# A change to a kernel

A Trainium2 kernel in raw Bass. Each change is traced through the code before it is run; then its result is given, and at the end why.

## The inputs

From the reference program:

~~~python
D_MODEL = 2048
BATCH = 1
SEQ = 256
DEPTH = 2
N_HEADS = 32
HEAD_DIM = 64
SWA_KV_HEADS = 4
SWA_WINDOW = 128
Q_BLOCK = 128
NSA_KV_HEADS = 4
CMP_LEN = 32
CMP_STRIDE = 16
CMP_HIDDEN = 512
SEL_LEN = 64
SEL_TOPK = 16
NSA_WINDOW = 512
D_FF = 5632
CONV_WIDTH = 3
RMS_EPS = 1e-6
MASK_VALUE = -1e30
FORCE_VALUE = 1e30
N_MIXERS = 2
N_SWA_LAYERS = (DEPTH + 1) // 2
N_NSA_LAYERS = DEPTH // 2
SWA_IN = N_HEADS * HEAD_DIM + 2 * SWA_KV_HEADS * HEAD_DIM
NSA_IN = N_HEADS * HEAD_DIM + 6 * NSA_KV_HEADS * HEAD_DIM + 3 * N_HEADS
F32 = jnp.float32
kernel_name = 'hybrid_swa_sink_nsa_convffn'
_drawn_inputs = setup_inputs
def setup_inputs(seed: int = 0) -> dict:
    key = jax.random.key(seed)
    ks = iter(jax.random.split(key, 32))
    def rnd(shape, scale):
        return jax.random.normal(next(ks), shape, jnp.float32) * scale
    HD = N_HEADS * HEAD_DIM
    return {
        'x': rnd((BATCH, SEQ, D_MODEL), 1.0),
        'norm_g': 1.0 + rnd((DEPTH, 4, D_MODEL), 0.02),
        'swa_w_in': rnd((N_SWA_LAYERS, D_MODEL, SWA_IN), D_MODEL ** -0.5),
        'swa_b_in': rnd((N_SWA_LAYERS, SWA_IN), 0.02),
        'swa_sinks': rnd((N_SWA_LAYERS, N_HEADS), 0.5),
        'swa_w_o': rnd((N_SWA_LAYERS, HD, D_MODEL), HD ** -0.5),
        'swa_b_o': rnd((N_SWA_LAYERS, D_MODEL), 0.02),
        'nsa_w_in': rnd((N_NSA_LAYERS, D_MODEL, NSA_IN), D_MODEL ** -0.5),
        'nsa_cmp_pe': rnd((N_NSA_LAYERS, 2, CMP_LEN, HEAD_DIM), 0.1),
        'nsa_cmp_w1': rnd((N_NSA_LAYERS, 2, CMP_LEN * HEAD_DIM, CMP_HIDDEN), (CMP_LEN * HEAD_DIM) ** -0.5),
        'nsa_cmp_b1': rnd((N_NSA_LAYERS, 2, CMP_HIDDEN), 0.02),
        'nsa_cmp_w2': rnd((N_NSA_LAYERS, 2, CMP_HIDDEN, HEAD_DIM), CMP_HIDDEN ** -0.5),
        'nsa_cmp_b2': rnd((N_NSA_LAYERS, 2, HEAD_DIM), 0.02),
        'nsa_w_o': rnd((N_NSA_LAYERS, HD, D_MODEL), HD ** -0.5),
        'ffn_w_gate': rnd((DEPTH, D_MODEL, D_FF), D_MODEL ** -0.5),
        'ffn_w_up': rnd((DEPTH, D_MODEL, D_FF), D_MODEL ** -0.5),
        'ffn_conv_w': rnd((DEPTH, CONV_WIDTH, D_FF), CONV_WIDTH ** -0.5),
        'ffn_conv_b': rnd((DEPTH, D_FF), 0.02),
        'ffn_w_down': rnd((DEPTH, D_FF, D_MODEL), D_FF ** -0.5),
    }
def setup_inputs(seed=0):
    import zlib
    import numpy as np
    out = dict(_drawn_inputs(seed))
    spreads = {}
    factors = {'nsa_cmp_b1': 6.862, 'nsa_cmp_b2': 4.131, 'ffn_conv_b': 3.557}
    for name, (base, spread) in spreads.items():
        noise = np.random.default_rng([zlib.crc32(name.encode()), seed]).standard_normal(out[name].shape)
        drawn = base * np.exp(spread * noise) if base else spread * noise
        out[name] = jnp.asarray(drawn.astype(out[name].dtype))
    for name, factor in factors.items():
        out[name] = (out[name] * factor).astype(out[name].dtype)
    return out
~~~

## The kernel

This version passes the check below. Parts that the changes do not touch are left out, as marked.

~~~python
from contextlib import ExitStack
import numpy as np
import concourse.bass as bass
from concourse import mybir
F32 = mybir.dt.float32
F32R = mybir.dt.float32r
ALU = mybir.AluOpType
ACT = mybir.ActivationFunctionType
P = 128
S = 256
D = 2048
F = 5632
HD = 64
NH = 32
GROUPS = 4
HPG = NH // GROUPS
KT = D // P
FT = F // P
UNIT = 512
UT = UNIT // P
NF = F // UNIT
CK = 2
CW = CK * UNIT
RING = 4
CH = KT // CK
CHF = FT // CK
WINDOW = 128
# ... lines 28 to 30 left out
FAR = 1e30
NO_KEY = 1e20
CAUSAL = S // 2 * 3
TT = S // P
KV0, Q0, O0, FF0, DN0 = 0, 1, 5, 9, 31
KC1, KS1, KW1, WK1, WV1, Q1, O1, FF1, DN1 = 35, 36, 37, 38, 39, 40, 44, 48, 70
UNITS = 74
LAG = 3
def first_chunk(u):
    longer = min(max(u - DN0, 0), 4) + min(max(u - DN1, 0), 4)
    return CH * u + (CHF - CH) * longer
# ... lines 42 to 53 left out
def build_program(nc, x, gains, stream, b_in, b_o, sinks, conv, pe, b1, w2, b2k, b2v, w_gates, out):
    with ExitStack() as ctx:
        def sb(name, shape, dt=F32, c=ctx):
            return c.enter_context(nc.sbuf_tensor(name, [P] + shape if isinstance(shape, list) else shape, dt))
        def sem(name):
            return ctx.enter_context(nc.semaphore(name))
        sets = [ctx.enter_context(nc.psum_tensor(f"set{i}", [P, UT, 512], F32)) for i in range(2)]
# ... lines 61 to 67 stand in the diff
        xT = sb("xT", [KT, S])
        half = sb("half", [2, UT, S])
        ones = sb("ones", [P])
        ident = sb("ident", [P])
        root = sb("root", [S])
        rnorm = sb("rnorm", [S])
        g_sb = sb("g_sb", [8, KT])
# ... lines 75 to 79 left out
        neg_sinks = sb("neg_sinks", [NH])
        b1_sb = sb("b1_sb", [2, UT])
        b2k_sb = sb("b2k_sb", [1])
# ... lines 83 to 96 stand in the diff
            hid = sb("hid", [FT, 2 * S], F32R, c)
# ... lines 98 to 103 stand in the diff
            with ExitStack() as c2:
                wg_split = sb("wg_split", [KT, 2, 96], F32R, c2)
                blocks = [sb(f"blocks{i}", [KT, 2, GROUPS * NC], F32R, c2) for i in range(2)]
                kc_raw = sb("kc_raw", [2, 2, S], F32, c2)
            sb("hold_o", [KT * 2 * S], F32R, c)
            with ExitStack() as c2:
                qg = sb("qg", [UT, S], F32, c2)
# ... lines 111 to 113 left out
            k_raw = sb("k_raw", [2, 2, S], F32, c)
            v_raw = sb("v_raw", [2, 2, S], F32, c)
# ... lines 116 to 123 left out
            gates = sb("gates", [TT, 96], F32, c)
# ... lines 125 to 128 left out
            bias = sb("bias", [HPG, CAUSAL], F32, c)
# ... lines 130 to 134 left out
            with ExitStack() as c2:
                wg_raw = sb("wg_raw", [KT, 96], F32, c2)
            sb("hold_s", [(4 + LAG) * CAUSAL], F32, c)
            neg_max = sb("neg_max", [2, TT], F32, c)
            sums = sb("sums", [2, TT], F32, c)
# ... lines 140 to 145 stand in the diff
            w2v_sb = sb("w2v_sb", [UT, HD], F32, c)
# ... lines 147 to 153 stand in the diff
        hf_ready, h_hi_ready, h_ready = sem("hf_ready"), sem("h_hi_ready"), sem("h_ready")
        y_sq_ready, sq_sum_ready, y_scaled = sem("y_sq_ready"), sem("sq_sum_ready"), sem("y_scaled")
        k_dup_ready, v_turned, v_ready = sem("k_dup_ready"), sem("v_turned"), sem("v_ready")
        staged, bias_ready = sem("staged"), sem("bias_ready")
        scores_ready, scores_read, exp_ready = sem("scores_ready"), sem("scores_read"), sem("exp_ready")
        total_ready, recip_ready, probs_ready = sem("total_ready"), sem("recip_ready"), sem("probs_ready")
        probs_turned, turned_copied = sem("probs_turned"), sem("turned_copied")
        o_ready, o_hi_ready, o_read = sem("o_ready"), sem("o_hi_ready"), sem("o_read")
        cw_ready, conv_step, gate_ready = sem("cw_ready"), sem("conv_step"), sem("gate_ready")
        hid_f, hid_hi, hid_ready = sem("hid_f"), sem("hid_hi"), sem("hid_ready")
        block_built, block_hi, block_ready = sem("block_built"), sem("block_hi"), sem("block_ready")
# ... lines 165 to 170 stand in the diff
        def items_before(layer, g=0):
            return (0 if layer == 0 else GROUPS * HPG) + g * len(attention_items(layer))
# ... lines 173 to 178 left out
        def set_of(u):
            if u in (KV0, KC1, KW1, WV1):
                return 1
            if Q0 <= u <= O0 or Q1 <= u <= O1 or u in (KS1, WK1):
                return 0
            base = next(b for b in (DN1, FF1, O1, DN0, FF0, O0) if u >= b)
            return (u - base) % 2
# ... lines 186 to 189 left out
            return None
        print("left", nc.sbuf_bytes_remaining)
# ... lines 192 to 198 stand in the diff
            with sp.Fori(0, CHUNKS // RING - 1) as n:
                for s in range(RING):
                    sp.wait_ge(lo_ready, n * RING + (s + 1))
                    sp.dma_start(raw[:, s, :], turns[n + 1, s]).then_inc(raw_in[s], 16)
# ... lines 203 to 207 left out
        def _(pool):
# ... lines 209 to 295 left out
        def _(pe):
            mm = nc.tensor.matmul
            def chunk(c, last_c, g, slot, u, rhs, width, kt0, at, tile_before=None):
                w = width
                for t in range(UT):
# ... lines 301 to 307 left out
                    for j in range(CK):
# ... lines 309 to 315 left out
                        if final:
                            low()
                            last = high()
                        else:
                            high()
                            last = low()
                last.then_inc(chunk_used, 1)
            def unit(u, source, lp=None, width=S, waits=None, tile_before=None, after_chunk=None):
                n = CHF if source is hid else CH
                v = before_in_set(u)
                more_g, more_e = (lp[0] * lp[1], lp[0] * lp[2]) if lp else (0, 0)
                at = None if v is None else more_e + (UT * v + 1)
                for c in range(n):
                    g0 = first_chunk(u) + c
                    if waits:
                        waits(c)
                    chunk(c, n - 1, more_g + g0, g0 % RING, u, lambda kt: source[:, kt, :], width, CK * c, at,
# ... lines 333 to 352 stand in the diff
                items = attention_items(layer)
                ib = items_before(layer) + g * len(items)
# ... lines 355 to 418 left out
            def after_q0(layer):
                def after(c):
# ... lines 421 to 435 left out
                    for g in range(GROUPS):
                        o = ps_o[0:NC, g * HD:(g + 1) * HD]
                        for t in range(UT):
                            mm(o, cmp_h[:, 1, t, g * NC:(g + 1) * NC], w2v_sb[:, t, :], start=t == 0, stop=False)
# ... lines 440 to 445 stand in the diff
                            lo = hs[:, kt, S + tt * P:S + (tt + 1) * P]
                            mm(o, lo, wg_split[:, kt, 0, :], start=kt == 0, stop=False)
                            mm(o, hi, wg_split[:, kt, 1, :], start=False, stop=False)
                            ins = mm(o, hi, wg_split[:, kt, 0, :], start=False, stop=kt == KT - 1)
                    ins.then_inc(gate_dot, 1)
# ... lines 451 to 463 stand in the diff
                unit(q0, hs, after_chunk=after_q0(layer))
                if layer == 1:
                    pe.wait_ge(kc_ready, 1)
                    pe.wait_ge(vc_ready, 1)
                    pe.wait_ge(gate_exp, 1)
# ... lines 469 to 476 left out
                g = GROUPS - 1
                unit(o0, os_, waits=o_waits, tile_before=attention(layer, UT * (q0 + g + 1), g, True))
# ... lines 479 to 489 stand in the diff
                    elif c == 0:
                        pe.wait_ge(hid_ready, NF * layer + NF - 2)
# ... lines 492 to 500 left out
        def _(act):
            A = nc.scalar.activation
# ... lines 503 to 511 left out
            def split(g0, more=0, turn=0):
                slot = g0 % RING
                act.wait_ge(raw_in[slot], turn + 16 * (g0 // RING + 1))
                if g0 >= RING:
                    act.wait_ge(chunk_used, more + (g0 - RING + 1))
                A(whi[:, slot, :], raw[:, slot, :], ACT.Copy).then_inc(hi_ready, 1)
            def loop_terms(lp):
                return (lp[0] * lp[1], lp[0] * (lp[1] // RING * 16), lp[0] * lp[2]) if lp else (0, 0, 0)
            def unit_first_half(u, lp=None, bias_of=None, scale=1.0, width=S):
                more, _, more_e = loop_terms(lp)
                n = CHF if (DN0 <= u < DN0 + 4 or u >= DN1) else CH
                act.wait_ge(chunk_used, more + (first_chunk(u) + n))
                st = set_of(u)
                if bias_of is None:
                    if scale == 1.0:
                        A(half[:, st, :, 0:width], sets[st][:, :, 0:width], ACT.Copy).then_inc(half_ready, UT)
                    else:
                        for t in range(UT):
                            A(half[:, st, t, :], sets[st][:, t, 0:S], ACT.Copy, scale=scale).then_inc(half_ready, 1)
                else:
# ... lines 532 to 565 stand in the diff
                    st = set_of(u)
# ... lines 567 to 575 stand in the diff
                ib = items_before(layer) + g * len(items)
                pairs = 16 * layer + 4 * g
# ... lines 578 to 615 left out
            def attention_unit(u, evac, step, lp=None):
                more, turn, _ = loop_terms(lp)
                g0 = first_chunk(u)
                for tile in range(CH * UT):
                    step(tile)
                    if tile >= UT and tile % UT == 0:
                        split(g0 + RING + tile // UT - 1, more, turn)
                evac()
                split(g0 + CH + RING - 1, more, turn)
            for g in range(RING):
                split(g)
# ... lines 627 to 649 stand in the diff
                            act.wait_ge(evacuated, UT * (u + 1))
                            A(cmp_h[:, n], cmp_z[:], ACT.Gelu_apprx_tanh).then_inc(cmp_h_ready, 1)
                        unit(u, evac)
                def after_values():
# ... lines 654 to 657 left out
                    for w in range(2):
                        act.wait_ge(v_turned, 2 + w)
                        A(v_nat[:, w].rearrange("p a b -> p (a b)"), sets[1][:, w, :], ACT.Copy).then_inc(v_ready, 1)
                    act.wait_ge(kc_done, 1)
# ... lines 662 to 672 stand in the diff
                        u, lp, scale=-HD ** -0.5, bias_of=lambda t: b_q[:, bass.ds(lp[0] * UT + (UT + t), 1)])
                if layer == 0:
# ... lines 675 to 682 left out
                bias_of = (lambda k: lambda t: b_o_sb[:, k * UT + t:k * UT + t + 1]) if layer == 0 else lambda k: None
                base = 8 * layer
# ... lines 685 to 696 stand in the diff
                    act.wait_ge(conv_step, f * 3 + (3 * NF * layer + 3))
                    A(gate[:], gate[:], ACT.Silu).then_inc(gate_ready, 1)
                    for c in range(CH, CH + RING - 1):
                        split(g0 + c, more, turn)
                    unit_first_half(ff + 1, lp)
# ... lines 702 to 707 stand in the diff
                        for k in range(2):
                            unit(dn + k, y_evac(dn + k, base + 4, k, lp), lp)
# ... lines 710 to 716 stand in the diff
            dve.wait_ge(const_in, 16 * N_CONST)
            V.tensor_scalar(b_q[:], b_in_sb[:, 0:16], -HD ** -0.5, None, ALU.mult).then_inc(o_read, 1)
            V.tensor_scalar(neg_sinks[:], sinks_sb[:], -1.0, None, ALU.mult).then_inc(prepared, 1)
            def split(g0, more=0):
                slot = g0 % RING
                dve.wait_ge(hi_ready, more + (g0 + 1))
                V.tensor_tensor(wlo[:, slot, :], raw[:, slot, :], whi[:, slot, :].bitcast(F32),
# ... lines 724 to 735 stand in the diff
                    split(g0 + n + RING - 1, more)
            def add_halves(u, dst, lp=None, scale=None, width=S):
                _, more_e = loop_terms(lp)
                st = set_of(u)
                for t in range(UT):
                    dve.wait_ge(half_ready, more_e + (UT * u + t + 1))
                    b, h = sets[st][:, t, width:2 * width], half[:, st, t, 0:width]
                    if scale is None:
                        ins = V.tensor_tensor(dst(t), h, b, ALU.add)
                    else:
                        ins = V.scalar_tensor_tensor(dst(t), b, scale, h, ALU.mult, ALU.add)
                    ins.then_inc(evacuated, 1)
            def finish_norm(k):
# ... lines 749 to 756 stand in the diff
                                                     g_sb[:, gain, q * 4 + t:q * 4 + t + 1], rnorm[:], ALU.mult, ALU.mult)
                    ins.then_inc(hf_ready, 1)
                def low(q):
                    dve.wait_ge(h_hi_ready, 4 * n + q + 1)
                    V.tensor_tensor(hs[:, q * 4:(q + 1) * 4, S:2 * S], half[:, q % 2],
                                    hs[:, q * 4:(q + 1) * 4, 0:S].bitcast(F32), ALU.subtract).then_inc(h_ready, 1)
                scaled(0)
                scaled(1)
                for q in range(4):
                    low(q)
# ... lines 767 to 773 stand in the diff
                        kt = q * 4 + t
                        ins = V.scalar_tensor_tensor(y[:, kt, :], y[:, kt, :], g_sb[:, gain, kt:kt + 1], rnorm[:],
                                                     ALU.mult, ALU.mult)
# ... lines 777 to 783 stand in the diff
                    add_halves(u, lambda t: y[:, bass.ds(i * (per * UT) + (k * UT + t), 1), :].rearrange("p a b -> p (a b)"), lp)
# ... lines 785 to 796 stand in the diff
                ib = items_before(layer) + g * len(items)
                at = attention_slots(layer, last)
# ... lines 799 to 857 left out
            def attention_unit(u, evac, step, lp=None):
                more, _ = loop_terms(lp)
                g0 = first_chunk(u)
                for tile in range(CH * UT):
                    step(tile)
                    if tile >= UT and tile % UT == 1:
                        split(g0 + RING + tile // UT - 1, more)
                evac()
                split(g0 + CH + RING - 1, more)
# ... lines 867 to 881 left out
            for g in range(RING):
                split(g)
# ... lines 884 to 905 stand in the diff
                                        ALU.subtract).then_inc(block_ready, 1)
# ... lines 907 to 912 stand in the diff
                            for t in range(UT):
                                dve.wait_ge(half_ready, UT * (u + 1))
                                if n and t == 0:
                                    dve.wait_ge(cmp_h_ready, 1)
                                st = set_of(u)
                                V.scalar_tensor_tensor(cmp_z[:, t, :], sets[st][:, t, w:2 * w], b1_sb[:, n, t:t + 1],
                                                       half[:, st, t, 0:w], ALU.add, ALU.add).then_inc(evacuated, 1)
# ... lines 920 to 953 stand in the diff
                                              ALU.mult, ALU.add)
                    ins.then_inc(conv_step, 1)
# ... lines 956 to 961 left out
                    g0 = first_chunk(ff + 1)
                    for c in range(RING, CH + RING - 1):
                        split(g0 + c, more)
                    up = gate_in
# ... lines 966 to 978 stand in the diff
                        lp = (i, 2 * CHF, 2 * UT)
                        for k in range(2):
                            unit(dn + k, y_evac(dn + k, base + 4, k, lp), lp)
                else:
# ... lines 983 to 991 stand in the diff
    a = {k: np.asarray(v) for k, v in a.items()}
    def chunks(w):
# ... lines 994 to 1000 left out
    for layer in range(2):
# ... lines 1002 to 1036 left out
~~~

## The check

Each version is built for the chip and then run in the instruction-level simulator with its race detector on. The run must end, and the outputs must be finite and agree with the reference within bounds. A version can fail by a data race, a semaphore race, a deadlock, NaN or inf, wrong values, a read of memory that it has not written, or a refusal by the build. The simulator fills memory that was never written with NaN and refuses most reads of bytes that still belong to an earlier tile. The race detector takes semaphore waits and drains, with what follows from them, as order. Queue order serves between TensorE's matmuls and transposes, except in the row-tile case below; on another engine it does not order a compute instruction's write after an earlier compute instruction's read, whatever the distance. It also counts as data races, when nothing orders them, two engines on one PSUM bank and 32-partition quadrant, reads included; two matmuls from different row tiles of one tiling mode into one bank and quadrant; and two Pool instructions in which different Q7 cores both read or both write the same 16 partitions, the cores being counted from each operand's start partition. A wait on an engine's compute instruction covers its earlier compute instructions. Most reads of SBUF or PSUM bytes last written under another tensor's name are refused, padding included.

## Change 1, to the kernel above

~~~diff
--- before.py
+++ after.py
@@ -61,7 +61,8 @@
         ps_scores = [sets[1][:, 0, :], sets[1][:, 1, :]]
         ps_turned = sets[1][:, 2, :]
         ps_o = sets[1][:, 3, :]
-        ps_mean = [sets[0][:, 0, 0:S], sets[0][:, 1, 0:S]]
+        ps_mean = sets[0][:, 0, 0:S]
+        ps_mean_x = [sets[1][:, 1, 0:S] if n % 2 else sets[0][:, 1, 0:S] for n in range(4)]
         raw = sb("raw", [RING, CW])
         whi = sb("whi", [RING, CW], F32R)
         wlo = sb("wlo", [RING, CW], F32R)
@@ -83,14 +84,12 @@
         b2v_sb = sb("b2v_sb", [HD])
         pe_sb = sb("pe_sb", [2, CMP_LEN])
         eps = sb("eps", [1])
+        spare = sb("spare", [1])
         with ExitStack() as c:
             hs = sb("hs", [KT, 2 * S], F32R, c)
         with ExitStack() as c:
+            sb("under_y", [KT, S], F32, c)
             y = sb("y", [KT, S], F32, c)
-            squares = sb("squares", [2, UT, S], F32, c)
-            sq_sum = sb("sq_sum", [UT, S], F32, c)
-            pad = sb("pad", [UT, S], F32, c)
-            del pad
         hold = ctx.enter_context(nc.sbuf_tensor("hold_h", [P, KT * 2 * S], F32R))
         del hold
         with ExitStack() as c:
@@ -98,6 +97,10 @@
             gate_in = sb("gate_in", [UT, S + 2], F32, c)
             gate = sb("gate", [UT, S], F32, c)
             cw = sb("cw", [UT, 4], F32, c)
+        with ExitStack() as c:
+            sb("under_squares", [FT, 2 * S], F32, c)
+            squares = sb("squares", [UT, S], F32, c)
+            sq_sum = sb("sq_sum", [UT, S], F32, c)
         with ExitStack() as c:
             with ExitStack() as c2:
                 os_ = sb("os", [KT, 2 * S], F32R, c2)
@@ -140,6 +143,7 @@
             sink_e = sb("sink_e", [2, TT], F32, c)
             total = sb("total", [2, TT], F32, c)
             recip = sb("recip", [2, TT], F32, c)
+            neg_r = sb("neg_r", [TT], F32, c)
             cmp_z = sb("cmp_z", [UT, GROUPS * NC], F32, c)
             cmp_h = sb("cmp_h", [2, UT, GROUPS * NC], F32, c)
             w2k_sb = sb("w2k_sb", [UT, P], F32, c)
@@ -147,7 +151,8 @@
         raw_in = [sem(f"raw_in{i}") for i in range(RING)]
         hi_ready, lo_ready, chunk_used = sem("hi_ready"), sem("lo_ready"), sem("chunk_used")
         half_ready, evacuated = sem("half_ready"), sem("evacuated")
-        const_in, late_in, x_in, filled = sem("const_in"), sem("late_in"), sem("x_in"), sem("filled")
+        const_in, late_in, filled = sem("const_in"), sem("late_in"), sem("filled")
+        x_in = [sem(f"x_in{q}") for q in range(4)]
         prepared = sem("prepared")
         x_ready, sq_ready, sq_used, mean_ready = sem("x_ready"), sem("sq_ready"), sem("sq_used"), sem("mean_ready")
         root_ready, rnorm_ready = sem("root_ready"), sem("rnorm_ready")
@@ -165,6 +170,8 @@
         cmp_h_ready, cleared = sem("cmp_h_ready"), sem("cleared")
         wg_hi, wg_ready, kc_done, gate_dot, kc_ready = sem("wg_hi"), sem("wg_ready"), sem("kc_done"), sem("gate_dot"), sem("kc_ready")
         vc_ready, gate_exp, gate_plus, gates_ready = sem("vc_ready"), sem("gate_exp"), sem("gate_plus"), sem("gates_ready")
+        rnorm_turned, neg_r_ready, q_summed = sem("rnorm_turned"), sem("neg_r_ready"), sem("q_summed")
+        summed, ffn_scaled = sem("summed"), sem("ffn_scaled")
         passed_dve, passed_pool = sem("passed_dve"), sem("passed_pool")
         out_ready, out_done = sem("out_ready"), sem("out_done")
         N_CONST = 11
@@ -192,7 +199,8 @@
         block = ctx.enter_context(nc.Block())
         @block.sync
         def _(sp):
-            sp.dma_start(xT[:], x).then_inc(x_in, 16)
+            for q in range(4):
+                sp.dma_start(xT[:, q * 4:(q + 1) * 4, :], x[:, q * 4:(q + 1) * 4, :]).then_inc(x_in[q], 16)
             for s in range(RING):
                 sp.dma_start(raw[:, s, :], stream[s]).then_inc(raw_in[s], 16)
             turns = stream.rearrange("(n s) p c -> n s p c", s=RING)
@@ -333,20 +341,19 @@
                           tile_before)
                     if after_chunk:
                         after_chunk(c)
-            def mean_of_squares(tile, n, ready, first, last, bank):
-                for t in range(n):
-                    ins = mm(ps_mean[bank], ones[:], tile[:, t, :], start=first and t == 0, stop=last and t == n - 1)
+            def sum_squares(out, tile, first, last):
+                for t in range(UT):
+                    ins = mm(out, ones[:], tile[:, t, :], start=first and t == 0, stop=last and t == UT - 1)
                 return ins
-            def prenorm(n):
-                if n == 0:
-                    pe.wait_ge(filled, 4)
-                for q in range(4):
-                    pe.wait_ge(sq_ready, 4 * n + q + 1)
-                    ins = mean_of_squares(squares[:, q % 2], UT, None, q == 0, q == 3, 1)
-                    ins.then_inc(sq_used if q < 3 else mean_ready, 1)
+            def x_squares(n, q):
+                pe.wait_ge(sq_ready, 4 * n + q + 1)
+                ins = sum_squares(ps_mean_x[n], sq_sum if q % 2 else squares, q == 0, q == 3)
+                ins.then_inc(sq_used if q < 3 else mean_ready, 1)
+            def x_squares_after(n):
+                return lambda c: x_squares(n, (1, 3, 5, 6).index(c)) if c in (1, 3, 5, 6) else None
             def postnorm(n):
                 pe.wait_ge(sq_sum_ready, 4 * n + 4)
-                mean_of_squares(sq_sum, UT, None, True, True, 0).then_inc(mean_ready, 1)
+                sum_squares(ps_mean, sq_sum, True, True).then_inc(mean_ready, 1)
             def h_waits(n):
                 return lambda c: pe.wait_ge(h_ready, 4 * n + (CK * c) // 4 + 1)
             def attention(layer, u_q, g, last):
@@ -440,6 +447,10 @@
                         ins = mm(o, ones[0:1, 0:NC], b2v_sb[0:1, :], start=False, stop=True)
                     pe.wait_ge(wg_ready, 1)
                     for tt in range(TT):
+                        ins = nc.tensor.transpose(ps_turned[:, S + tt * P:S + (tt + 1) * P],
+                                                  rnorm[:, tt * P:(tt + 1) * P], ident[:])
+                    ins.then_inc(rnorm_turned, 1)
+                    for tt in range(TT):
                         o = ps_o[:, S + tt * 96:S + (tt + 1) * 96]
                         for kt in range(KT):
                             hi = hs[:, kt, tt * P:(tt + 1) * P]
@@ -451,13 +462,17 @@
                 return after
             for layer in range(2):
                 q0, o0, ff, dn = ((Q0, O0, FF0, DN0), (Q1, O1, FF1, DN1))[layer]
-                prenorm(2 * layer)
                 hw = h_waits(2 * layer)
                 if layer == 0:
+                    pe.wait_ge(filled, 4)
+                    for q in range(4):
+                        x_squares(0, q)
                     unit(KV0, hs, waits=hw)
                 else:
-                    for u in (KC1, KS1, KW1):
-                        unit(u, hs, waits=hw)
+                    unit(KC1, hs, waits=hw, after_chunk=x_squares_after(2))
+                    pe.wait_ge(root_ready, 5)
+                    unit(KS1, hs)
+                    unit(KW1, hs)
                     for n, u in enumerate((WK1, WV1)):
                         pe.wait_ge(block_ready, n + 1)
                         unit(u, blocks[n][:].rearrange("p k a b -> p k (a b)"), width=GROUPS * NC)
@@ -479,11 +494,12 @@
                 for u in range(o0 + 1, o0 + 4):
                     unit(u, os_)
                 postnorm(2 * layer)
-                prenorm(2 * layer + 1)
-                hw = h_waits(2 * layer + 1)
-                with pe.Fori(0, NF) as f:
-                    for u in (ff, ff + 1):
-                        unit(u, hs, lp=(f, 2 * CH, 2 * UT), waits=hw if u == ff else None)
+                unit(ff, hs, waits=h_waits(2 * layer + 1), after_chunk=x_squares_after(2 * layer + 1))
+                pe.wait_ge(root_ready, 4 * layer + 3)
+                unit(ff + 1, hs)
+                with pe.Fori(0, NF - 1) as f:
+                    for u in (ff + 2, ff + 3):
+                        unit(u, hs, lp=(f, 2 * CH, 2 * UT))
                 def hid_waits(c):
                     if c % 2 == 0 and c // 2 >= NF - 2:
                         pe.wait_ge(hid_ready, NF * layer + c // 2 + 1)
@@ -532,34 +548,44 @@
                     for t in range(UT):
                         A(half[:, st, t, :], sets[st][:, t, 0:S], ACT.Identity, bias=bias_of(t),
                           scale=scale).then_inc(half_ready, 1)
-            def unit(u, evac, lp=None, tail=True):
+            def unit(u, evac, lp=None, done=RING):
                 more, turn, _ = loop_terms(lp)
                 n = CHF if (DN0 <= u < DN0 + 4 or u >= DN1) else CH
                 g0 = first_chunk(u)
                 last = u == UNITS - 1
-                for c in range(RING, n + (0 if last else RING - 1)):
+                for c in range(done, n + (0 if last else RING - 1)):
                     split(g0 + c, more, turn)
                 evac()
                 if not last:
                     split(g0 + n + RING - 1, more, turn)
-            def finish_norm(bank, k):
+            def finish_norm(mean, k):
+                A(spare[:], eps[:], ACT.Sqrt)
                 act.wait_ge(mean_ready, k + 1)
-                A(root[:], ps_mean[bank], ACT.Sqrt, bias=eps[:], scale=1.0 / D).then_inc(root_ready, 1)
-            def prenorm(n):
+                A(root[:], mean, ACT.Sqrt, bias=eps[:], scale=1.0 / D).then_inc(root_ready, 1)
+            def x_squares(n, q):
+                if q >= 2:
+                    act.wait_ge(sq_used, 3 * n + q - 1)
+                A(sq_sum[:] if q % 2 else squares[:], xT[:, q * 4:(q + 1) * 4, :], ACT.Square).then_inc(sq_ready, 1)
+            def first_norm():
                 for q in range(4):
-                    if n == 0:
-                        act.wait_ge(x_in, 16)
-                    else:
-                        act.wait_ge(x_ready, 4 * (n - 1) + q + 1)
-                    if q >= 2:
-                        act.wait_ge(sq_used, 3 * n + q - 1)
-                    A(squares[:, q % 2], xT[:, q * 4:(q + 1) * 4, :], ACT.Square).then_inc(sq_ready, 1)
-                if n == 0:
-                    act.wait_ge(filled, 4)
-                finish_norm(1, 2 * n)
+                    act.wait_ge(x_in[q], 16)
+                    x_squares(0, q)
+                act.wait_ge(filled, 4)
+                finish_norm(ps_mean_x[0], 0)
                 for q in range(4):
-                    act.wait_ge(hf_ready, 4 * n + q + 1)
+                    act.wait_ge(hf_ready, q + 1)
                     A(hs[:, q * 4:(q + 1) * 4, 0:S], half[:, q % 2], ACT.Copy).then_inc(h_hi_ready, 1)
+            def prenorm(n, gain, u):
+                g0 = first_chunk(u)
+                for q in range(4):
+                    act.wait_ge(x_ready, 4 * (n - 1) + q + 1)
+                    for t in range(UT):
+                        kt = q * 4 + t
+                        ins = A(hs[:, kt, 0:S], xT[:, kt, :], ACT.Copy, scale=g_sb[:, gain, kt:kt + 1])
+                    ins.then_inc(h_hi_ready, 1)
+                    x_squares(n, q)
+                    for c in ((), (4,), (5,), (6, 7))[q]:
+                        split(g0 + c)
             def y_evac(u, base, k, lp=None, bias_of=None):
                 def evac():
                     unit_first_half(u, lp, bias_of)
@@ -567,9 +593,9 @@
                     i, per = (lp[0], 2) if lp else (0, 0)
                     more_e = lp[0] * lp[2] if lp else 0
                     act.wait_ge(evacuated, more_e + UT * (u + 1))
-                    if base + k >= 2:
-                        act.wait_ge(sq_sum_ready, i * per + (base + k - 1))
-                    A(squares[:, k % 2], y[:, bass.ds(i * (per * UT) + k * UT, UT), :], ACT.Square).then_inc(y_sq_ready, 1)
+                    if base + k >= 1:
+                        act.wait_ge(sq_sum_ready, i * per + (base + k))
+                    A(squares[:], y[:, bass.ds(i * (per * UT) + k * UT, UT), :], ACT.Square).then_inc(y_sq_ready, 1)
                 return evac
             def attention(layer, g, last):
                 items = attention_items(layer)
@@ -627,23 +653,26 @@
             act.wait_ge(const_in, 16 * N_CONST)
             for layer in range(2):
                 q0, o0, ff, dn = ((Q0, O0, FF0, DN0), (Q1, O1, FF1, DN1))[layer]
-                if layer == 1:
-                    act.wait_ge(chunk_used, first_chunk(KC1))
-                    act.dma_start(wg_raw[:], w_gates).then_inc(late_in, 16)
-                    act.dma_start(w2k_sb[:, :, 0:HD], w2[:, 0]).then_inc(late_in, 16)
-                    act.dma_start(w2k_sb[:, :, HD:P], w2[:, 0]).then_inc(late_in, 16)
-                    act.dma_start(w2v_sb[:], w2[:, 1]).then_inc(late_in, 16)
-                prenorm(2 * layer)
                 if layer == 0:
+                    first_norm()
                     unit(KV0, lambda: unit_first_half(KV0, bias_of=lambda t: b_in_sb[:, 16 + t:17 + t]))
                 else:
-                    unit(KC1, lambda: unit_first_half(KC1))
-                    act.wait_ge(late_in, 64)
-                    A(wg_split[:, :, 0, :], wg_raw[:], ACT.Copy).then_inc(wg_hi, 1)
+                    prenorm(2, 4, KC1)
+                    def kc_evac():
+                        finish_norm(ps_mean_x[2], 4)
+                        act.dma_start(wg_raw[:], w_gates).then_inc(late_in, 16)
+                        act.dma_start(w2k_sb[:, :, 0:HD], w2[:, 0]).then_inc(late_in, 16)
+                        act.dma_start(w2k_sb[:, :, HD:P], w2[:, 0]).then_inc(late_in, 16)
+                        act.dma_start(w2v_sb[:], w2[:, 1]).then_inc(late_in, 16)
+                        unit_first_half(KC1)
+                    unit(KC1, kc_evac, done=CH)
                     for n, u in enumerate((KS1, KW1)):
                         unit(u, lambda u=u: unit_first_half(u))
                         act.wait_ge(block_built, n + 1)
                         A(blocks[n][:, :, 0, :], block_f[:], ACT.Copy).then_inc(block_hi, 1)
+                        if n == 0:
+                            act.wait_ge(late_in, 64)
+                            A(wg_split[:, :, 0, :], wg_raw[:], ACT.Copy).then_inc(wg_hi, 1)
                     for n, u in enumerate((WK1, WV1)):
                         def evac(u=u, n=n):
                             unit_first_half(u, width=GROUPS * NC)
@@ -662,11 +691,14 @@
                     A(kc_all[:], ps_turned[:, 0:GROUPS * NC], ACT.Identity, bias=b2k_sb[:]).then_inc(kc_ready, 1)
                     act.wait_ge(gate_dot, 1)
                     A(vc_all[0:NC, :], ps_o[0:NC, 0:S], ACT.Copy).then_inc(vc_ready, 1)
-                    A(gates[:].rearrange("p a b -> p (a b)"), ps_o[:, S:S + TT * 96], ACT.Exp,
-                      scale=-1.0).then_inc(gate_exp, 1)
+                    act.wait_ge(neg_r_ready, 1)
+                    for tt in range(TT):
+                        ins = A(gates[:, tt, :], ps_o[:, S + tt * 96:S + (tt + 1) * 96], ACT.Exp,
+                                scale=neg_r[:, tt:tt + 1])
+                    ins.then_inc(gate_exp, 1)
                 def q_evac(u, lp=None):
                     if layer == 1:
-                        return lambda: unit_first_half(u, lp, scale=-HD ** -0.5)
+                        return lambda: unit_first_half(u, lp)
                     if lp is None:
                         return lambda: unit_first_half(u, lp, scale=-HD ** -0.5, bias_of=lambda t: b_q[:, t:t + 1])
                     return lambda: unit_first_half(
@@ -685,12 +717,15 @@
                 attention_unit(o0, y_evac(o0, base, 0, None, bias_of(0)), attention(layer, GROUPS - 1, True))
                 for k in range(1, 4):
                     unit(o0 + k, y_evac(o0 + k, base, k, None, bias_of(k)))
-                finish_norm(0, 4 * layer + 1)
-                prenorm(2 * layer + 1)
-                with act.Fori(0, NF) as f:
-                    lp = (f, 2 * CH, 2 * UT)
+                finish_norm(ps_mean, 4 * layer + 1)
+                prenorm(2 * layer + 1, 4 * layer + 2, ff)
+                def ffn_pair(ff, lp, f, first=False):
                     more, turn, _ = loop_terms(lp)
-                    unit(ff, lambda: unit_first_half(ff, lp), lp)
+                    def evac():
+                        if first:
+                            finish_norm(ps_mean_x[2 * layer + 1], 4 * layer + 2)
+                        unit_first_half(ff, lp)
+                    unit(ff, evac, lp, done=CH if first else RING)
                     g0 = first_chunk(ff + 1)
                     for c in range(RING, CH):
                         split(g0 + c, more, turn)
@@ -702,6 +737,9 @@
                     split(g0 + CH + RING - 1, more, turn)
                     act.wait_ge(hid_f, f + (NF * layer + 1))
                     A(hid[:, bass.ds(f * UT, UT), 0:S], gate[:], ACT.Copy).then_inc(hid_hi, 1)
+                ffn_pair(ff, None, 0, True)
+                with act.Fori(0, NF - 1) as f:
+                    ffn_pair(ff + 2, (f, 2 * CH, 2 * UT), f + 1)
                 if layer == 0:
                     with act.Fori(0, 2) as i:
                         lp = (i, 2 * CHF, 2 * UT)
@@ -710,7 +748,7 @@
                 else:
                     for k in range(4):
                         unit(dn + k, y_evac(dn + k, base + 4, k))
-                finish_norm(0, 4 * layer + 3)
+                finish_norm(ps_mean, 4 * layer + 3)
         @block.vector
         def _(dve):
             V = nc.vector
@@ -724,12 +762,12 @@
                                 ALU.subtract).then_inc(lo_ready, 1)
             def loop_terms(lp):
                 return (lp[0] * lp[1], lp[0] * lp[2]) if lp else (0, 0)
-            def unit(u, evac, lp=None):
+            def unit(u, evac, lp=None, done=RING):
                 more, _ = loop_terms(lp)
                 n = CHF if (DN0 <= u < DN0 + 4 or u >= DN1) else CH
                 g0 = first_chunk(u)
                 last = u == UNITS - 1
-                for c in range(RING, n + (0 if last else RING - 1)):
+                for c in range(done, n + (0 if last else RING - 1)):
                     split(g0 + c, more)
                 evac()
                 if not last:
@@ -749,8 +787,9 @@
                 dve.wait_ge(root_ready, k + 1)
                 V.reciprocal(rnorm[:], root[:]).then_inc(rnorm_ready, 1)
                 dve.wait_ge(rnorm_ready, k + 1)
-            def prenorm(n, gain):
-                finish_norm(2 * n)
+            def first_norm():
+                n, gain = 0, 0
+                finish_norm(0)
                 def scaled(q):
                     for t in range(UT):
                         ins = V.scalar_tensor_tensor(half[:, q % 2, t, :], xT[:, q * 4 + t, :],
@@ -767,7 +806,14 @@
                     if q + 2 < 4:
                         dve.wait_ge(h_ready, 4 * n + q + 1)
                         scaled(q + 2)
-            def postnorm(n, gain, last=False):
+            def low_of_h(n, gain, q):
+                dve.wait_ge(h_hi_ready, 4 * n + q + 1)
+                for t in range(UT):
+                    kt = q * 4 + t
+                    ins = V.scalar_tensor_tensor(hs[:, kt, S:2 * S], xT[:, kt, :], g_sb[:, gain, kt:kt + 1],
+                                                 hs[:, kt, 0:S].bitcast(F32), ALU.mult, ALU.subtract)
+                ins.then_inc(h_ready, 1)
+            def norms(n, gain, u=None):
                 finish_norm(2 * n + 1)
                 for q in range(4):
                     for t in range(UT):
@@ -777,7 +823,22 @@
                     ins.then_inc(y_scaled, 1)
                     dve.wait_ge(y_scaled, 4 * n + q + 1)
                     V.tensor_tensor(xT[:, q * 4:(q + 1) * 4, :], xT[:, q * 4:(q + 1) * 4, :], y[:, q * 4:(q + 1) * 4, :],
-                                    ALU.add).then_inc(out_ready if last else x_ready, 1)
+                                    ALU.add).then_inc(x_ready if u is not None else out_ready, 1)
+                    if u is not None:
+                        if q >= 1:
+                            low_of_h(n + 1, gain + 1, q - 1)
+                        for c in ((), (), (4,), (5,))[q]:
+                            split(first_chunk(u) + c)
+                if u is not None:
+                    low_of_h(n + 1, gain + 1, 3)
+                    split(first_chunk(u) + 6)
+                    split(first_chunk(u) + 7)
+            def row_of_r(tiles):
+                return rnorm[:].unsqueeze(1).to_broadcast([P, tiles, S])
+            def times_r(u, t, k):
+                dve.wait_ge(evacuated, UT * (u + 1))
+                V.tensor_tensor(t, t, row_of_r(t.shape[1]), ALU.mult).then_inc(summed, 1)
+                dve.wait_ge(summed, k)
             def y_evac(u, base, k, lp=None):
                 def evac():
                     i, per = (lp[0], 2) if lp else (0, 0)
@@ -785,12 +846,12 @@
                     dve.wait_ge(y_sq_ready, i * per + (base + k + 1))
                     if lp is not None and k == 0:
                         dve.wait_ge(sq_sum_ready, i * per + (base + k))
-                        V.tensor_tensor(sq_sum[:], sq_sum[:], squares[:, k % 2], ALU.add).then_inc(sq_sum_ready, 1)
+                        V.tensor_tensor(sq_sum[:], sq_sum[:], squares[:], ALU.add).then_inc(sq_sum_ready, 1)
                     elif k == 0:
-                        V.tensor_copy(sq_sum[:], squares[:, k % 2]).then_inc(sq_sum_ready, 1)
+                        V.tensor_copy(sq_sum[:], squares[:]).then_inc(sq_sum_ready, 1)
                     else:
                         dve.wait_ge(sq_sum_ready, i * per + (base + k))
-                        V.tensor_tensor(sq_sum[:], sq_sum[:], squares[:, k % 2], ALU.add).then_inc(sq_sum_ready, 1)
+                        V.tensor_tensor(sq_sum[:], sq_sum[:], squares[:], ALU.add).then_inc(sq_sum_ready, 1)
                 return evac
             def attention(layer, g, last):
                 items = attention_items(layer)
@@ -884,22 +945,23 @@
             for layer in range(2):
                 q0, o0, ff, dn = ((Q0, O0, FF0, DN0), (Q1, O1, FF1, DN1))[layer]
                 if layer == 0:
-                    dve.wait_ge(x_in, 16)
-                prenorm(2 * layer, 4 * layer)
-                if layer == 0:
+                    for q in range(4):
+                        dve.wait_ge(x_in[q], 16)
+                    first_norm()
                     unit(KV0, lambda: add_halves(KV0, lambda t: (k_raw if t < 2 else v_raw)[:, 0, t % 2, :]))
                     dve.wait_ge(evacuated, UT * (KV0 + 1))
                     duplicate(0)
                 else:
-                    unit(KC1, lambda: add_halves(KC1, lambda t: kc_raw[:, t // 2, t % 2, :]))
-                    dve.wait_ge(evacuated, UT * (KC1 + 1))
+                    def kc_evac():
+                        finish_norm(4)
+                        add_halves(KC1, lambda t: kc_raw[:, t // 2, t % 2, :])
+                    unit(KC1, kc_evac, done=CH)
+                    times_r(KC1, kc_raw[:].rearrange("p a b s -> p (a b) s"), 1)
                     build_blocks(0)
-                    dve.wait_ge(wg_hi, 1)
-                    V.tensor_tensor(wg_split[:, :, 1, :], wg_raw[:], wg_split[:, :, 0, :].bitcast(F32),
-                                    ALU.subtract).then_inc(wg_ready, 1)
                     for n, u in enumerate((KS1, KW1)):
                         unit(u, lambda: add_halves(u, lambda t: (k_raw if t < 2 else v_raw)[:, n, t % 2, :]))
-                        dve.wait_ge(evacuated, UT * (u + 1))
+                        times_r(u, k_raw[:, n], 2 * n + 2)
+                        times_r(u, v_raw[:, n], 2 * n + 3)
                         duplicate(n)
                         dve.wait_ge(block_hi, n + 1)
                         V.tensor_tensor(blocks[n][:, :, 1, :], block_f[:], blocks[n][:, :, 0, :].bitcast(F32),
@@ -907,6 +969,9 @@
                         if n == 0:
                             dve.wait_ge(block_ready, 1)
                             build_blocks(1)
+                            dve.wait_ge(wg_hi, 1)
+                            V.tensor_tensor(wg_split[:, :, 1, :], wg_raw[:], wg_split[:, :, 0, :].bitcast(F32),
+                                            ALU.subtract).then_inc(wg_ready, 1)
                     for n, u in enumerate((WK1, WV1)):
                         w = GROUPS * NC
                         def evac():
@@ -920,34 +985,55 @@
                         unit(u, evac)
                 def q_dst(t):
                     return qg[:, t, :]
+                def q_evac(u, lp):
+                    if layer == 0:
+                        add_halves(u, q_dst, lp, scale=-HD ** -0.5)
+                        return
+                    more_e = lp[0] * lp[2] if lp else 0
+                    st = set_of(u)
+                    dve.wait_ge(half_ready, more_e + UT * (u + 1))
+                    for t in range(UT):
+                        ins = V.tensor_tensor(half[:, st, t, :], half[:, st, t, :], sets[st][:, t, S:2 * S], ALU.add)
+                        ins.then_inc(q_summed, 1)
+                    for t in range(UT):
+                        dve.wait_ge(q_summed, more_e + (UT * (u - q0) + t + 1))
+                        V.scalar_tensor_tensor(qg[:, t, :], half[:, st, t, :], -HD ** -0.5, rnorm[:],
+                                               ALU.mult, ALU.mult).then_inc(evacuated, 1)
                 def q0_evac():
                     if layer == 1:
+                        dve.wait_ge(rnorm_turned, 1)
+                        V.tensor_scalar(neg_r[:], ps_turned[:, S:2 * S].rearrange("p (t c) -> p t c", t=TT)[:, :, 0],
+                                        -1.0, None, ALU.mult).then_inc(neg_r_ready, 1)
                         dve.wait_ge(gate_exp, 1)
                         V.tensor_scalar(gates[:], gates[:], 1.0, None, ALU.add).then_inc(gate_plus, 1)
                         dve.wait_ge(gate_plus, 1)
                         V.reciprocal(gates[:], gates[:]).then_inc(gates_ready, 1)
-                    add_halves(q0, q_dst, scale=-HD ** -0.5)
+                    q_evac(q0, None)
                 unit(q0, q0_evac)
                 with dve.Fori(0, GROUPS - 1) as g:
                     lp = (g, CH, UT)
-                    attention_unit(q0 + 1, lambda: add_halves(q0 + 1, q_dst, lp, scale=-HD ** -0.5),
+                    attention_unit(q0 + 1, lambda: q_evac(q0 + 1, lp),
                                    attention(layer, g, False), lp)
                 base = 8 * layer
                 attention_unit(o0, y_evac(o0, base, 0), attention(layer, GROUPS - 1, True))
                 for k in range(1, 4):
                     unit(o0 + k, y_evac(o0 + k, base, k))
                 dve.wait_ge(evacuated, UT * (o0 + 4))
-                postnorm(2 * layer, 4 * layer + 1)
-                dve.wait_ge(x_ready, 4 * (2 * layer + 1))
-                prenorm(2 * layer + 1, 4 * layer + 2)
-                V.memset(gate_in[:, :, 0:2], 0.0).then_inc(cleared, 1)
-                dve.wait_ge(cleared, 1 + 2 * layer)
-                with dve.Fori(0, NF) as f:
-                    lp = (f, 2 * CH, 2 * UT)
-                    more, _ = loop_terms(lp)
+                norms(2 * layer, 4 * layer + 1, ff)
+                def ffn_pair(ff, lp, f, first=False):
+                    more, more_e = loop_terms(lp)
                     steps = f * 3 + 3 * NF * layer
-                    unit(ff, lambda: add_halves(ff, lambda t: gate_in[:, t, 2:], lp), lp)
-                    dve.wait_ge(evacuated, f * (2 * UT) + UT * (ff + 1))
+                    scaled = f * 2 + 2 * NF * layer
+                    def evac():
+                        if first:
+                            finish_norm(4 * layer + 2)
+                            V.memset(gate_in[:, :, 0:2], 0.0).then_inc(cleared, 1)
+                            dve.wait_ge(cleared, 1 + 2 * layer)
+                        add_halves(ff, lambda t: gate_in[:, t, 2:], lp)
+                    unit(ff, evac, lp, done=CH if first else RING)
+                    dve.wait_ge(evacuated, more_e + UT * (ff + 1))
+                    V.tensor_tensor(gate_in[:, :, 2:], gate_in[:, :, 2:], row_of_r(UT), ALU.mult).then_inc(ffn_scaled, 1)
+                    dve.wait_ge(ffn_scaled, scaled + 1)
                     dve.wait_ge(cw_ready, f + (NF * layer + 1))
                     for t in range(UT):
                         ins = V.tensor_scalar(gate[:, t, :], gate_in[:, t, 2:], cw[:, t, 2:3], cw[:, t, 3:4],
@@ -966,13 +1052,19 @@
                     dve.wait_ge(conv_step, steps + 3)
                     add_halves(ff + 1, lambda t: up[:, t, 2:], lp)
                     split(g0 + CH + RING - 1, more)
-                    dve.wait_ge(evacuated, f * (2 * UT) + UT * (ff + 2))
+                    dve.wait_ge(evacuated, more_e + UT * (ff + 2))
+                    V.tensor_tensor(up[:, :, 2:], up[:, :, 2:], row_of_r(UT), ALU.mult).then_inc(ffn_scaled, 1)
+                    dve.wait_ge(ffn_scaled, scaled + 2)
                     dve.wait_ge(gate_ready, f + (NF * layer + 1))
                     V.tensor_tensor(gate[:], gate[:], up[:, :, 2:], ALU.mult).then_inc(hid_f, 1)
                     dve.wait_ge(hid_hi, f + (NF * layer + 1))
                     V.tensor_tensor(hid[:, bass.ds(f * UT, UT), S:2 * S], gate[:],
                                     hid[:, bass.ds(f * UT, UT), 0:S].bitcast(F32), ALU.subtract).then_inc(hid_ready, 1)
+                ffn_pair(ff, None, 0, True)
+                with dve.Fori(0, NF - 1) as f:
+                    ffn_pair(ff + 2, (f, 2 * CH, 2 * UT), f + 1)
                 if layer == 0:
+                    dve.wait_ge(hid_ready, NF)
                     V.memset(sq_sum[:], 0.0).then_inc(cleared, 1)
                     dve.wait_ge(cleared, 2)
                     with dve.Fori(0, 2) as i:
@@ -983,9 +1075,7 @@
                     for k in range(4):
                         unit(dn + k, y_evac(dn + k, base + 4, k))
                 dve.wait_ge(evacuated, UT * (dn + 4))
-                postnorm(2 * layer + 1, 4 * layer + 3, last=layer == 1)
-                if layer == 0:
-                    dve.wait_ge(x_ready, 8)
+                norms(2 * layer + 1, 4 * layer + 3, KC1 if layer == 0 else None)
 def kernel(**a):
     import concourse.bacc as bacc
     from concourse.bass_utils import run_bass_kernel_spmd
~~~

### Trace

1. Hunks in order.
 - PSUM names: `ps_mean` keeps set 0 bank 0. `ps_mean_x[n]` is set 0 bank 1 for even n and set 1 bank 1 for odd n.
 - SBUF: `spare` is new. `y` moves up 16384 B. `squares` (one buffer now) and `sq_sum` move to 90112 B above the end of `hold_h`. `neg_r` is new.
 - Semaphores: `x_in` splits into four. `rnorm_turned`, `neg_r_ready`, `q_summed`, `summed` and `ffn_scaled` are new.
 - SP: x is loaded in four DMAs.
 - PE: x-squares run inside KC1 and ff after chunks 1, 3, 5, 6. Two `root_ready` waits are added. `after_q0` transposes `rnorm` into `ps_turned[:, S:]`. The first FFN pair is peeled.
 - ACT: `prenorm` writes x·g as the high half and does splits 4 to 7. The late DMAs move into `kc_evac`. The gates' Exp takes `neg_r`.
 - DVE: `norms` fuses postnorm with the low halves. The 1/rms factor is applied after the matmuls, by `times_r`, `q_evac` and `ffn_pair`.

2. Does `y` collide with `hs`? Each kt row of `hs` is 512*4 = 2048 B, so `y` at +16384 lies on hs kt 8..15, and y kt 0..7 lie on hs kt 8..11. ACT writes hs kt 8..11 at q=2, after `act.wait_ge(x_ready, 4 * (n - 1) + q + 1)`, so y quarters 0, 1, 2 have been read. At q=3 it writes kt 12..15 over y kt 8..15, after x_ready for the last quarter. DVE's `low_of_h` writes only after `h_hi_ready`, which follows from those waits. The overlap is ordered.

3. `squares` and `sq_sum` against FFN buffers. `hid` takes 44*512*4 = 90112 B, so `squares` (90112..94208) lies on `gate_in` (to 94240), and `sq_sum` (to 98304) lies on the end of `gate_in` and on `gate` (to 98336). `cw` begins at 98336, clear of both. `gate_in` is first written after `finish_norm(4 * layer + 2)` on DVE. That needs root_ready, which needs mean_ready, the last squares matmul. On the way out of the FFN, `dve.wait_ge(hid_ready, NF)` precedes the layer-0 memset, and ACT's DN squares wait on `evacuated`. Those aliases hold. Which attention tensors share the bytes depends on left-out allocations, and nothing is assumed about them.

4. Does interleaving the x-squares deadlock? For ff:
 - ACT's q=1 split(4) needs chunk_used g0+1, so chunk 0, so h_ready for q0. DVE gives that in its iteration q=1 after h_hi q0.
 - ACT's q=2 squares need sq_used 3n+1, which PE gives after chunk 1.
 - Split 5 needs chunk 1. Chunk 2 needs h_ready q1, from DVE iteration 2.
 - ACT's q=3 squares need sq_used 3n+2, after chunk 3. Splits 6 and 7 need chunks 2 and 3.
 - Chunk 4 needs h_ready q2 (DVE iteration 3). Chunk 6 needs q3 (after the loop).

 Every wait is met. `unit(..., done=CH)` then splits 8..10 and, after the evac, 11, so none is missed or repeated.

5. The mean's PSUM banks. For n=1, 3 the mean is in set 1 bank 1 while ff fills set 0. ff+1 goes to set 1 and is preceded by `pe.wait_ge(root_ready, 4 * layer + 3)`, the increment of k = 4l+2. For n=2 it is set 0 bank 1 while KC1 fills set 1, with wait 5 before KS1. `ps_mean` in set 0 bank 0 is read by ACT before h_ready can arise, so ff's first write to it is ordered.

6. Peeled pairs: 1 + (NF-1) = 11. The loop units ff+2 and ff+3 advance 16 chunks, a multiple of RING. For f=0, `scaled` is f+1 = 1 → 2 and 3, following the first pair's 1 and 2. The middle trip f=5 gives 12, and the last f=9 gives pair index 10, scaled 20. Counts agree.

7. Who reads `rnorm` late? In layer 1 PE transposes it. It was written at `finish_norm(4)`, and `pe.wait_ge(wg_ready, 1)` comes from DVE after that, so the read is ordered. All its partitions hold the same row, since the ones matmul fills 128 rows, so column 0 of each transposed block is r per token. The values are right: `neg_r` = -r, as Exp's scale on partition = token.

8. Where does that transpose land? `ps_turned = sets[1][:, 2, :]`, so columns 256..511 of set 1 bank 2, all four quadrants. Who else uses that bank then? ACT does: `A(kc_all[:], ps_turned[:, 0:GROUPS * NC], ACT.Identity, ...).then_inc(kc_ready, 1)`, after `act.wait_ge(kc_done, 1)`. Different columns do not help: the Trainium skill's PSUM page says that a collision goes by bank and quadrant, whatever the addresses.

9. Is there a wait between the two? PE's order in `after` is the left-out lines, the value loop into `ps_o`, `pe.wait_ge(wg_ready, 1)`, then the new transposes. The printed wait on `kc_ready` stands only after `unit(q0, hs, after_chunk=after_q0(layer))`, hence after the transposes. `wg_ready` comes from DVE's KS1 trip, two or more units earlier, so it says nothing of kc_all. In the old code the next write to bank 2 came after that kc_ready wait.

10. Could another chain order them? After kc_all, ACT goes to `act.wait_ge(gate_dot, 1)`, which PE raises after the transposes. ACT performs no split in between, so ahead of the transposes no chunk on PE can depend on kc_all's end except through kc_ready. Could kc's matmul come after the transposes instead? Nothing printed after them raises kc_done, and PE waits for kc_ready soon after. So `kc_done` must be raised in the left-out lines 421 to 435, ahead of the value loop. A kc_ready wait hidden there would make the printed one redundant, and none is shown.

11. The same bank has a second pair: DVE's `V.tensor_scalar(neg_r[:], ps_turned[:, S:2 * S]...)` waits only on `rnorm_turned`. It reads bank 2 with no order to ACT's kc_all read, and reads count too. On the later side, PE waits `gate_exp`, which follows `neg_r_ready`, so the next probability transposes are ordered after DVE's read.

12. Remaining places. `q_evac` reads `half` and PSUM after half_ready, and takes `q_summed` before rereading. `times_r` waits evacuated, then summed 1..5: KC1 gives 1, KS1 2 and 3, KW1 4 and 5. `spare` is only written, and between two of its writes ACT waits for DVE work that follows a wait on `root_ready`. The moved DMAs wait behind mean_ready, and `late_in` 64 is waited before wg_raw is read. These close.

13. Weighing: values and deadlock look sound. The PE transpose into set 1 bank 2 beside ACT's unordered read of kc from that bank is a PSUM bank conflict in layer 1, present whatever the timing because no semaphore joins them. DVE's read of the bank is a second one. Only a hidden kc_ready wait would undo the first. The expected outcome is a data race.

Verdict before the run: it fails with a data race (chance of passing: 13 in 100).

### Result

The version failed with a data race.

~~~text
PsumBankConflict: PSUM bank conflict (core 0): DVE READ(set1) and the earlier Activation READ(set1) both use PSUM bank 6, partitions 0-31, and nothing orders them: the earlier instruction is Activation instruction #710 and engine DVE is only synchronized with Activation instructions through #707.
Prior Instruction I-9097 : ACT Activation wait:S[kc_done]>=1 out=[dt.float32@kc_all_set:[[60, 128], [1, 60]]] in=[dt.float32@set1_set+1024:[[2048, 128], [1, 60]], dt.float32@b2k_sb_set:[[1, 128], [1, 1]], 1, 0] func=ActivationFunctionType.Identity  update:S[kc_ready]++1
Current Instruction I-11531 : DVE TensorScalarPtr wait:S[rnorm_turned]>=1 out=[dt.float32@neg_r_set:[[2, 128], [1, 2]]] in=[dt.float32@set1_set+1280:[[2048, 128], [128, 2]], -1] op0=AluOpType.mult reverse0=False op1=AluOpType.bypass reverse1=False apply_transpose=False is_tensor_scalar_addr=False is_scalar_tensor_tensor=False is_tensor_tensor_scan=False negate_second_output=False  update:S[neg_r_ready]++1
~~~

## Trying a fix

Step 11 names this pair: bank 6 is set 1 bank 2; Activation #710 is the kc_all read, raising kc_ready, and DVE's neg_r read waits only rnorm_turned, leaving DVE synchronized through #707. DVE must also wait for kc_ready before that read.

~~~diff
--- before.py
+++ after.py
@@ -1003,4 +1003,5 @@
                     if layer == 1:
                         dve.wait_ge(rnorm_turned, 1)
+                        dve.wait_ge(kc_ready, 1)
                         V.tensor_scalar(neg_r[:], ps_turned[:, S:2 * S].rearrange("p (t c) -> p t c", t=TT)[:, :, 0],
                                         -1.0, None, ALU.mult).then_inc(neg_r_ready, 1)
~~~

The wait puts DVE's read after ACT's, and no cycle appears: kc_all precedes ACT's wait on neg_r_ready. The pair of step 9 was not reported; ACT's splits in q0 likely wait, through chunk_used, for chunks after the transposes. In that case a kc_ready wait on PE before the transposes could deadlock, so none is added. The risks are that this order is absent, or that a later fault in left-out attention code or in the aliases shows. Chance of passing: 72 in 100.

The patched version passed the check.

The run confirms that the added wait orders the two reads; the patched version was not run on a chip. The patch cures the fault and keeps the whole change. It gives up only the freedom of the `neg_r` read to come before `kc_all`. The cause's "must also wait" is too strong: Activation could have computed `neg_r` itself. The chunk order in the forecast is a guess at left-out lines.

## Why change 1 failed

The check's rule decides the case: two engines on one PSUM bank and quadrant need an order, reads included, even for disjoint columns. PE raises `rnorm_turned`, and it carries no order after Activation's read.

Before the change, DVE's first printed step in `q0_evac` was `dve.wait_ge(gate_exp, 1)`, which Activation raises after `kc_all`, and DVE made no such read of the bank.

A run on a chip can be harmed. The Trainium skill's PSUM page reports that overlapping ScalarE and VectorE reads of one bank and quadrant raise `PSUM_COLLISION`, and that colliding readers mostly get wrong data. Whether the two reads would overlap here was not run.

The trace in hindsight. The verdict was right, but the ranking put another pair first: PE's transposes against Activation's `kc_all` read. The reported pair is step 11's, named second.

The patched version keeps those transposes and PE's order, and it passed, so step 13's "no semaphore joins them" is false of that pair. An order from the `kc_all` read to the transposes would have reached DVE through `rnorm_turned`, and the message shows that none did. The order must therefore run from the transposes to that read, and a `kc_ready` wait on PE, which step 13 calls the only remedy, is not what supplies it. Step 10's "no chunk on PE can depend on kc_all's end" looks in one direction only; the printed lines do not show in full how the other order arises.

Step 6's "`scaled` is f+1 = 1 → 2 and 3" is wrong: the argument is 1, `scaled` is 2, and the waits are for 3 and 4. Step 10's place for `kc_done` and step 9's claim about old writes to bank 2 rest on unprinted code.

To carry over. When a change makes one engine read or write a PSUM bank and quadrant that another engine also uses, look for an order between the two accesses, in either direction and direct or through other waits, even for disjoint columns and for two reads; the semaphore of the PE instruction that produced the data need not supply it.
